# Decoder layer with feed-forward, retention and RWKV-style mixing over prompt and samples

A Trainium2 kernel in raw Bass, and a series of changes to it. Each change is traced through the code, then its result is given.

Each fp32 operand of the large products is split into a high and a low float32r part, ScalarE making the first and VectorE the second, and TensorE sums three matmuls per product in PSUM. The layer normalises, runs feed-forward blocks, then for each of four mixing steps computes projections, one retention head and two RWKV pairs, before merging the outputs. SBUF regions are reused between phases by resetting `place[0]`, and PSUM is one tensor of eight banks. Bass code writes each engine's stream by hand: named steps in `RW_PE`, `RW_ACT`, `RW_DVE` and `RW_POOL` are counted on one semaphore per engine, and `at` turns a step's name and unit number into the count to wait for. The Pool queue brings in the per-step parameters and states and stores the new states under completion semaphores.

## The inputs

The reference program's inputs, by name, type and shape:

~~~text
x_prompt: float32 [1, 256, 2048]
x_sample: float32 [8, 4, 2048]
state_ret: float32 [1, 8, 4, 256, 512]
state_rwkv: float32 [1, 8, 16, 64, 64]
state_shift: float32 [1, 8, 3360]
norm_ffn1: float32 [1, 2048]
ffn1_w_gu: float32 [1, 2048, 11264]
ffn1_w_down: float32 [1, 5632, 2048]
norm_mix: float32 [1, 2048]
w_in: float32 [1, 2048, 13600]
w_ret_o: float32 [1, 2048, 2048]
rwkv_mu: float32 [1, 3360]
rwkv_w0: float32 [1, 1024]
rwkv_w_up: float32 [1, 64, 1024]
rwkv_a0: float32 [1, 1024]
rwkv_a_up: float32 [1, 64, 1024]
rwkv_g_up: float32 [1, 160, 1024]
rwkv_k_k: float32 [1, 1024]
rwkv_k_a: float32 [1, 1024]
rwkv_r_k: float32 [1, 16, 64]
rwkv_ln_w: float32 [1, 1024]
rwkv_ln_b: float32 [1, 1024]
w_rwkv_o: float32 [1, 1024, 2048]
w_out: float32 [1, 2048, 2048]
norm_ffn2: float32 [1, 2048]
ffn2_w_gu: float32 [1, 2048, 11264]
ffn2_w_down: float32 [1, 5632, 2048]
norm_final: float32 [2048]
~~~

## The kernel

This version passes the check below. Parts that the changes do not touch are left out, as marked.

~~~python
from contextlib import ExitStack
import numpy as np
import concourse.bass as bass
from concourse import mybir
F32, F32R = mybir.dt.float32, mybir.dt.float32r
ALU, ACT = mybir.AluOpType, mybir.ActivationFunctionType
P = 128
D = 2048
KT = D // P
FF = 5632
HALF = FF // 2
HT = HALF // P
SEQ, SB, ST = 256, 8, 4
NS = SB * ST
T = SEQ + NS
RH, DK, DV = 4, 256, 512
VT = DV // P
RW = 1024
PAIRS = RW // P
N = 64
CH = 64
BLK = 2048
EPS = 1e-6
GN_EPS = 64e-5
KAPPA = float(np.exp(np.float32(-0.5)))
GATE1 = 160 - P
PP = 3 * P + 3 * SB + 11
C_SHIFT = 3 * P
C_MU = C_SHIFT + 3 * SB
C_W0, C_A0, C_KK, C_KA, C_RK, C_LNW, C_LNB, C_OKA = (C_MU + 3 + n for n in range(8))
RC = 384 + NS + NS + 4
LEVELS = (2, 4, 8, 16, 32)
SLOTS = 4
LOADS, MIX_LOADS = 5, 8
RET_PE = ("v_turned", "k_turned", "scores", "kv0", "kv1", "o_prompt") + tuple(
    f"{w}{b}{e}" for b in range(SB) for w, e in (("cross", ""), ("kv_s", "e"), ("kv_s", "o"))) + ("norm",)
RET_ACT = ("v_out", "k_out", "state0", "state1", "o_prompt_out", "squared", "root")
RET_DVE = ("q_scaled", "masked", "k_owned", "o_sample_out", "done")
RW_PE = ("lora", "kk_sum", "turned", "bonus", "prod_b", "prod_k", "prod_s", "x1") + tuple(
    f"{w}{s}" for s in LEVELS for w in ("y", "d")) + ("nv", "gh") + (
    "upd0", "u1", "upd1", "u2", "upd2", "u3", "upd3", "u_s", "u_s_turned", "upd_s", "out", "mean", "var")
RW_ACT = ("gates", "square", "root", "exps", "turned_out", "eye") + tuple(f"y_out{s}" for s in LEVELS) + (
    "nv_out", "h_out", "us_out", "y_prompt_out", "y_square", "y_root")
RW_DVE = ("shifted", "summed", "kk_max", "abk", "rk", "bonus", "masked_b", "masked_k", "masked_s", "x1") + tuple(
    f"x{s}" for s in LEVELS) + (
    "g_out", "s1", "u1", "s2", "u2", "s3", "u3", "s4", "ub", "s_s", "y", "centred", "done")
RW_POOL = ("lm1",) + tuple(f"lm{s}" for s in LEVELS)
def build(nc, d):
    with ExitStack() as ctx:
        place = [-(-nc.sbuf_base // 32) * 32]
        def sb(name, shape, dt=F32, at=None):
            size = int(np.prod(shape[1:])) * 4
            offset = place[0] if at is None else at
            if at is None:
                place[0] += -(-size // 32) * 32
            return nc.alloc_sbuf_tensor_at("sb_" + name, list(shape), dt, offset=offset)
        def sem(name):
            return ctx.enter_context(nc.semaphore(name))
        psum = ctx.enter_context(nc.psum_tensor("psum", [P, 8, 512], F32))
# ... lines 60 to 137 left out
        vb = sb("vb", [NS, SB, P], at=own_at + 4 * SB * P)
        pt = sb("pt", [P, 4, P])
        qt = sb("qt", [P, 4, P])
        xt = sb("xt", [P, 4, P])
        ym = sb("ym", [P, 4, P])
        ms = sb("ms", [NS, 4, 2, NS])
        lm_s = sb("lm_s", [NS, 2, NS])
        xm_s = sb("xm_s", [NS, 2, NS])
        xt_s = sb("xt_s", [NS, 2, NS])
        ym_s = sb("ym_s", [NS, 2, NS])
        nv = sb("nv", [P, 3, P])
        gm = sb("gm", [P, 3, P])
        hT = sb("hT", [P, 2, P])
        hr = sb("hr", [P, 2, NS])
        um = sb("um", [P, 2, P])
        um_s = sb("um_s", [NS, P])
        st = sb("st", [P, 4, P])
        stt = sb("stt", [P, P])
        us = sb("us", [P, 2, NS])
        ysb = sb("ysb", [P, T])
        yc = sb("yc", [P, T])
        rw_end = place[0]
        print("sbuf ends", ffn_end, ret_end, rw_end, nc.sbuf_usable_end)
        place[0] = mix
        or_hi = sb("or_hi", [P, RH * VT, T], F32R)
        or_lo = sb("or_lo", [P, RH * VT, T], F32R)
        part = sb("part", [P, KT, T])
        place[0] = arena
        ow_hi = sb("ow_hi", [P, PAIRS, T], F32R)
        ow_lo = sb("ow_lo", [P, PAIRS, T], F32R)
        mg_at = mix
        m_hi = sb("m_hi", [P, KT, T], F32R, at=mg_at)
        m_lo = sb("m_lo", [P, KT, T], F32R, at=mg_at + 4 * KT * T)
        gate_m = sb("gate_m", [P, 2, T], at=mix + 12 * KT * T)
        prod_m = sb("prod_m", [P, 2, T], at=mix + 12 * KT * T + 8 * T)
        assert max(ffn_end, ret_end, rw_end, mix + 12 * KT * T + 16 * T) <= nc.sbuf_usable_end
        raw_landed = [sem("raw_landed0"), sem("raw_landed1")]
        hi_made, lo_made = sem("hi_made"), sem("lo_made")
        used = sem("used")
        psum_free = [sem("psum_free0"), sem("psum_free1")]
        loaded, mix_loaded = sem("loaded"), sem("mix_loaded")
        spilled, x_back = sem("spilled"), sem("x_back")
        act_chain, dve_chain = sem("act_chain"), sem("dve_chain")
        x_made = sem("x_made")
        squares, square_used, root_made = sem("squares"), sem("square_used"), sem("root_made")
        normed, normed_hi, normed_lo = sem("normed"), sem("normed_hi"), sem("normed_lo")
        gate_made, gate_used = sem("gate_made"), sem("gate_used")
        hidden, hidden_hi, hidden_lo = sem("hidden"), sem("hidden_hi"), sem("hidden_lo")
        merged, merged_hi, merged_lo = sem("merged"), sem("merged_hi"), sem("merged_lo")
        o_hi, o_lo = sem("o_hi"), sem("o_lo")
        lora_shifted, lora_made = sem("lora_shifted"), sem("lora_made")
        last_made, last_sent = sem("last_made"), sem("last_sent")
        ret_pe, ret_act, ret_dve = sem("ret_pe"), sem("ret_act"), sem("ret_dve")
        rw_pe, rw_act, rw_dve, rw_pool = sem("rw_pe"), sem("rw_act"), sem("rw_dve"), sem("rw_pool")
        rc_landed, pp_landed = sem("rc_landed"), sem("pp_landed")
        s_landed = [sem(f"s_landed{i}") for i in range(SLOTS)]
        s_sent = [sem(f"s_sent{i}") for i in range(SLOTS)]
        s_new = sem("s_new")
        rp_sent, wp_sent, ws_sent = sem("rp_sent"), sem("wp_sent"), sem("ws_sent")
        stored = sem("stored")
        def at(steps, name, unit):
            return unit * len(steps) + (steps.index(name) + 1)
        def is_first(i):
            return isinstance(i, int) and i == 0
        def wait(eng, s, value):
            if not (isinstance(value, int) and value <= 0):
                eng.wait_ge(s, value)
        def loop(eng, count, body):
            body(0)
            if count > 1:
                with eng.Fori(1, count) as i:
                    body(i)
        class Chain:
            def __init__(self, eng, s):
                self.eng, self.s, self.n, self.base = eng, s, 0, 0
            def do(self, ins, wait=True):
                ins.then_inc(self.s, 1)
                self.n += 1
                if wait:
                    self.eng.wait_ge(self.s, self.base + self.n)
            def loop(self, count, body):
                before = self.n
                body(0)
                per = self.n - before
                if count > 1:
                    with self.eng.Fori(1, count) as i:
                        self.base, self.n = i * per, before
                        body(i)
                        assert self.n - before == per, (self.n - before, per)
                    self.base, self.n = 0, before + per * count
        taken = [0, 0]
        def phase(nb, npairs, times):
            b, g = taken
            taken[0] += nb * times
            taken[1] += npairs * times
            return b, g
# ... lines 234 to 242 left out
        DOWN = HT * P // 2
        LORA2 = KT * GATE1
        def units_free_of_retention(eng, i):
            eng.wait_ge(rp_sent, i * 32 + 32)
            for s in s_sent:
                eng.wait_ge(s, i * (16 * SB // SLOTS) + 16 * SB // SLOTS)
        def units_free_of_rwkv(eng, i):
            eng.wait_ge(rw_dve, i * (2 * len(RW_DVE)) + 2 * len(RW_DVE))
            eng.wait_ge(ws_sent, i * 32 + 32)
            eng.wait_ge(wp_sent, i * 64 + 64)
        def mixing_over(eng):
            units_free_of_rwkv(eng, RH - 1)
            eng.wait_ge(last_sent, 16 * (RH + 1))
        def mixed_in(eng, i):
            for s in range(2):
                eng.wait_ge(psum_free[s], i * 5 + (mix_ph[1] // 2 + 5))
# ... lines 259 to 261 left out
            def load(n, first, src, cols=BLK):
                wait(sp, lo_made, n + (first - 1))
                sp.dma_start(raw[:, first % 2, 0:cols], src).then_inc(raw_landed[first % 2], 16)
            def run(ph, times, src, widths):
                def body(i):
                    for j, cols in enumerate(widths):
                        load(i * len(widths), ph[0] + j, src[i, j, :, 0:cols], cols)
                loop(sp, times, body)
            def feed(n, gu, down):
                for f in range(2):
                    run(ffn[n][f][0], HT // 2, gu[f], [BLK] * 4)
                    run(ffn[n][f][1], 4, down[f], [DOWN] * 8)
# ... lines 274 to 285 left out
        def _(pe):
            def products(out, wh, wl, xh, xl, start, stop):
                pe.matmul(out, wh, xh, start=start, stop=False)
                pe.matmul(out, wh, xl, start=False, stop=False)
                return pe.matmul(out, wl, xh, start=False, stop=stop)
# ... lines 291 to 310 left out
            def norm(r):
                for k in range(KT):
                    pe.wait_ge(squares, r * KT + k + 1)
                    pe.matmul(psum[:, 4, 0:T], mean_w[:, :], sq[:, k % 2, :],
                              start=(k == 0), stop=(k == KT - 1)).then_inc(square_used, 1)
            pe.wait_ge(loaded, 16 * LOADS)
            def normed_by(r):
                return lambda k: (normed_lo, r * KT + k + 1)
# ... lines 319 to 322 left out
                    def up(i):
                        pair(i, up_ph, 0, 0, 2, KT, h_hi, h_lo, ready=normed_by(2 * n) if is_first(i) and f == 0 else None)
                        pair(i, up_ph, 2, 1, 2, KT, h_hi, h_lo)
                    loop(pe, HT // 2, up)
                    done = (2 * n + f) * (HT // 2)
                    def down(i):
                        pair(i, down_ph, 0, 0, 4, HT, g_hi, g_lo,
                             ready=(lambda k: (hidden_lo, done + k // 2 + 1)) if is_first(i) else None)
                        pair(i, down_ph, 4, 1, 4, HT, g_hi, g_lo)
# ... lines 332 to 336 left out
            def projections(i):
                ph = (*mix_ph, 18, 10)
                for j in range(8):
                    pair(i, ph, 2 * j, j, 2, KT, h_hi, h_lo)
                for j in range(8, 10):
                    pair(i, ph, 8 + j, j, 1, KT, h_hi, h_lo, widths=(P,))
            def transpose(out, in_, n=P):
                return pe.transpose(out, in_, ident[0:n, 0:n])
            def retention(h):
                def step(mm):
                    mm.then_inc(ret_pe, 1)
                def after(s, steps, name):
                    pe.wait_ge(s, at(steps, name, h))
# ... lines 350 to 394 left out
                for bb in range(SB):
                    slot = bb % SLOTS
                    pe.wait_ge(s_landed[slot], h * (16 * SB // SLOTS) + 16 * (bb // SLOTS + 1))
                    for m in range(VT):
                        for e in range(2):
# ... lines 400 to 413 left out
            def rwkv(p):
                def step(mm):
                    mm.then_inc(rw_pe, 1)
                def after(s, steps, name):
                    pe.wait_ge(s, at(steps, name, p))
                pe.wait_ge(rw_dve, p * len(RW_DVE))
                pe.wait_ge(pp_landed, p * 32 + 32)
                pe.matmul(psum[:, 4, 0:T], pp[0:64, 0:P], lora[0:64, 0, :], start=True, stop=True)
                pe.matmul(psum[:, 5, 0:T], pp[64:P, 0:P], lora[64:P, 0, :], start=True, stop=True)
# ... lines 423 to 437 left out
                for n, s in enumerate((bc, kc)):
                    if n:
                        after(rw_dve, RW_DVE, "bonus")
                    for hd in range(2):
                        r = slice(64 * hd, 64 * hd + 64)
                        for tt in range(2):
                            cols = slice(tt * P, (tt + 1) * P)
                            mm = pe.matmul(psum[:, 4 + 2 * n + hd, tt * 256:tt * 256 + 256], s[r, cols], ar[r, :, cols],
                                           start=True, stop=True, skip_group_check=True)
                    step(mm)
                after(rw_dve, RW_DVE, "masked_b")
                pe.wait_ge(mix_loaded, 16 * MIX_LOADS)
                for hd in range(2):
                    r = slice(64 * hd, 64 * hd + 64)
                    for n, s in enumerate((bc, kc)):
                        c = n * 2 * NS
                        mm = pe.matmul(psum[0:NS, 4 + hd, c:c + 2 * NS], s[r, SEQ:T], ar[r, :, SEQ:T],
                                       start=True, stop=True, skip_group_check=True)
                step(mm)
                after(rw_dve, RW_DVE, "masked_s")
                after(rw_act, RW_ACT, "eye")
                after(rw_pool, RW_POOL, "lm1")
                ev = ident[:, :].rearrange("p (b two) -> p b two", two=2)[:, :, 0]
                for q in range(4):
                    mm = pe.matmul(psum[:, 5, q * 64:(q + 1) * 64], lm[:, q, :], ev, start=True, stop=True)
                for hd in range(2):
# ... lines 464 to 501 left out
                for hd in range(2):
                    v = slice(64 * hd, 64 * hd + 64)
                    for tt in range(2):
                        pe.matmul(psum[:, 5, tt * P + hd * 64:tt * P + hd * 64 + 64], xt[:, 2 * hd + tt, :], nv[:, tt, v],
                                  start=True, stop=True)
                        pe.matmul(psum[v, 6, tt * P:(tt + 1) * P], tok[:, tt, 0, v], xt[:, 2 * hd + tt, :],
                                  start=True, stop=True)
                    pe.matmul(psum[0:NS, 5, 256 + hd * 64:320 + hd * 64], xt_s[:, hd, :], nv[0:NS, 2, v],
# ... lines 510 to 512 left out
                for c in range(4):
                    tt, off = divmod(c * CH, P)
                    r = slice(off, off + CH)
                    if c == 0:
                        after(rw_dve, RW_DVE, "g_out")
                        after(rw_act, RW_ACT, "h_out")
                    else:
                        after(rw_dve, RW_DVE, f"s{c}")
                        step(pe.matmul(psum[r, 4, 0:P], hT[:, tt, r], st[:, c - 1, :], start=True, stop=True))
                        after(rw_dve, RW_DVE, f"u{c}")
                    pe.matmul(psum[:, 7, 0:P], tok[r, tt, 1, :], um[r, tt, :], start=True, stop=False)
                    step(pe.matmul(psum[:, 7, 0:P], tok[r, tt, 2, :], tok[r, tt, 3, :], start=False, stop=True))
                for bb in range(SB):
                    for hd in range(2):
                        v = slice(64 * hd, 64 * hd + 64)
                        mm = pe.matmul(psum[v, 5, bb * 8:bb * 8 + 8], s0[v, bb, :], hr[v, :, bb * ST:(bb + 1) * ST],
                                       start=True, stop=True, skip_group_check=True)
                step(mm)
                after(rw_act, RW_ACT, "us_out")
                step(transpose(psum[0:NS, 6, 0:P], us[:, 0, :]))
                after(rw_dve, RW_DVE, "ub")
                for q in range(2):
                    bs = slice(4 * q, 4 * q + 4)
                    pe.matmul(psum[:, 4 + q, :], tok_s[:, 1, :], ub[:, bs, :], start=True, stop=False)
                    mm = pe.matmul(psum[:, 4 + q, :], tok_s[:, 2, :], vb[:, bs, :], start=False, stop=True)
                step(mm)
                after(rw_dve, RW_DVE, "s4")
                for tt in range(2):
                    for hd in range(2):
                        v = slice(64 * hd, 64 * hd + 64)
                        pe.matmul(psum[v, 7, tt * P:(tt + 1) * P], tok[:, tt, 3, v], qt[:, 2 * hd + tt, :],
                                  start=(tt == 0), stop=False, skip_group_check=True)
                        pe.matmul(psum[v, 7, tt * P:(tt + 1) * P], um[:, tt, v], pt[:, 2 * hd + tt, :],
                                  start=False, stop=False, skip_group_check=True)
                for c in range(1, 4):
                    pe.matmul(psum[:, 7, c * CH:(c + 1) * CH], st[:, c - 1, :], ar[:, 1, c * CH:(c + 1) * CH],
                              start=False, stop=True, skip_group_check=True)
                for hd in range(2):
                    v = slice(64 * hd, 64 * hd + 64)
                    pe.matmul(psum[v, 7, SEQ:T], tok_s[:, 3, v], ms[:, 2 * hd + 1, 1, :], start=False, stop=False,
                              skip_group_check=True)
                    mm = pe.matmul(psum[v, 7, SEQ:T], um_s[:, v], ms[:, 2 * hd, 1, :], start=False, stop=True,
                                   skip_group_check=True)
                step(mm)
                after(rw_dve, RW_DVE, "y")
# ... lines 558 to 560 left out
            pe.wait_ge(lora_made, 1)
            pe.wait_ge(mix_loaded, 16 * MIX_LOADS)
            with pe.Fori(0, RH) as i:
                projections(i)
# ... lines 565 to 582 left out
        def _(act):
            ch = Chain(act, act_chain)
            def split(n, first, cols=BLK):
                slot = first % 2
                act.wait_ge(raw_landed[slot], n * 8 + 16 * (first // 2 + 1))
                wait(act, used, n + (first - 1))
                act.activation(w_hi[:, slot, 0:cols], raw[:, slot, 0:cols], ACT.Copy).then_inc(hi_made, 1)
# ... lines 590 to 608 left out
                    def hidden_part(i):
                        act.wait_ge(hidden, i + (done + 1))
                        act.activation(g_hi[:, bass.ds(i * 2, 2), :], prod[:, :, :], ACT.Copy).then_inc(hidden_hi, 1)
# ... lines 612 to 626 left out
                    def down(i):
                        for j in range(8):
                            split(i * 8, bd + j, DOWN)
# ... lines 630 to 636 left out
            def z_copy(dst, tiles, g, w=P):
# ... lines 638 to 640 left out
                for a in range(tiles):
                    ins = act.activation(sample[:, a, :, 1:], psum[0:w, s + a, SEQ:T].rearrange("p (b t) -> p b t", t=ST),
                                         ACT.Copy)
                    if a < tiles - 1:
                        ch.do(ins, wait=False)
                ins.then_inc(psum_free[g % 2], 1)
            act.wait_ge(spilled, 16)
            act.wait_ge(used, b + 2)
# ... lines 649 to 657 left out
            def projections(i):
                b, g = mix_ph
                def read_out(j):
                    act.wait_ge(used, i * 18 + (b + (2 * j + 2 if j < 8 else 9 + j)))
                    s = 2 * ((g + j) % 2)
                    if j < 3:
# ... lines 664 to 668 left out
                    else:
                        ins = act.activation(vg[:, 1, j - 6, :], psum[:, s, 0:T], ACT.Silu)
                    ins.then_inc(psum_free[(g + j) % 2], 1)
                n = 0
                for j in range(10):
# ... lines 674 to 681 left out
            def retention(h):
                def step(ins):
                    ins.then_inc(ret_act, 1)
                def after(s, steps, name):
                    act.wait_ge(s, at(steps, name, h))
# ... lines 687 to 691 left out
                act.wait_ge(rc_landed, h * 16 + 16)
                act.wait_ge(rp_sent, h * 32)
                for tt in range(2):
                    ch.do(act.activation(k_tok[:, tt, :], psum[:, 7, tt * 256:(tt + 1) * 256], ACT.Copy,
# ... lines 696 to 707 left out
            def rwkv(p):
                def step(ins):
                    ins.then_inc(rw_act, 1)
                def after(s, steps, name):
                    act.wait_ge(s, at(steps, name, p))
# ... lines 713 to 725 left out
                after(rw_pe, RW_PE, "turned")
                ch.do(act.activation(tok[:, :, :, :].rearrange("p a b c -> p a (b c)"), psum[:, 4:6, :], ACT.Copy), wait=False)
                step(act.activation(tok_s[:, :, :].rearrange("p b c -> p (b c)"), psum[0:NS, 6, :], ACT.Copy))
                ch.do(act.activation(xm[:, :, :], ident[:, :].unsqueeze(1).broadcast_to([P, 4, P]), ACT.Copy), wait=False)
                step(act.activation(xm_s[:, :, :], ident[0:NS, 0:NS].unsqueeze(1).broadcast_to([NS, 2, NS]), ACT.Copy))
                for s in LEVELS:
# ... lines 732 to 739 left out
                ch.do(act.activation(hT[:, :, :].rearrange("p a b -> p (a b)"), psum[:, 6, 0:256], ACT.Copy), wait=False)
                ch.do(act.activation(hr[:, 1, :], ar[:, 1, SEQ:T], ACT.Copy), wait=False)
                step(act.activation(hr[:, 0, :], psum[:, 6, 256:256 + NS], ACT.Copy))
                after(rw_pe, RW_PE, "u_s")
# ... lines 744 to 751 left out
            def mix_step(i):
                projections(i)
                retention(i)
                act.wait_ge(ret_dve, at(RET_DVE, "done", i))
                for q in range(2):
                    rwkv(i * 2 + q)
                    act.wait_ge(rw_dve, at(RW_DVE, "done", i * 2 + q))
# ... lines 759 to 767 left out
                def hi_part(i):
                    act.wait_ge(merged, i + 1)
                    act.activation(m_hi[:, bass.ds(i * 2, 2), :], prod_m[:, :, :], ACT.Copy).then_inc(merged_hi, 1)
# ... lines 771 to 788 left out
            def out(i):
                for j in range(4):
                    split(i * 4, w_out_ph[0] + j)
# ... lines 792 to 795 left out
        def _(dve):
            ch = Chain(dve, dve_chain)
            do = ch.do
            def split(n, first, cols=BLK):
                slot = first % 2
                dve.wait_ge(hi_made, n + (first + 1))
                dve.tensor_tensor(w_lo[:, slot, 0:cols], raw[:, slot, 0:cols], w_hi[:, slot, 0:cols].bitcast(F32),
                                  ALU.subtract).then_inc(lo_made, 1)
# ... lines 804 to 806 left out
                def tile(k):
                    out = x[:, k, :] if r == 3 else prod[:, k % 2, :]
                    dve.scalar_tensor_tensor(out=out, in0=x[:, k, :], scalar=gains[:, r, k:k + 1], in1=scale[:, :],
                                             op0=ALU.mult, op1=ALU.mult).then_inc(normed, 1)
# ... lines 811 to 830 left out
                    def product(i):
                        dve.wait_ge(used, i * 4 + (b + 4))
                        dve.wait_ge(gate_made, i + (gates + 1))
                        wait(dve, hidden_lo, i + done)
                        s = 2 * ((g + 1) % 2)
                        dve.tensor_tensor(prod[:, :, :], psum[:, s:s + 2, 0:T], gate[:, :, :], ALU.mult).then_inc(hidden, 1)
                        dve.wait_ge(hidden, i + (done + 1))
                        dve.sem_inc(psum_free[(g + 1) % 2], 1)
                    def low(i):
                        dve.wait_ge(hidden_hi, i + (done + 1))
                        pr = bass.ds(i * 2, 2)
                        dve.tensor_tensor(g_lo[:, pr, :], prod[:, :, :], g_hi[:, pr, :].bitcast(F32),
                                          ALU.subtract).then_inc(hidden_lo, 1)
# ... lines 844 to 856 left out
            def add(times, per, b, g, cols, factor, final):
                def take(i, j):
                    dve.wait_ge(used, i * per + (b + (j + 1) * per // 2))
                    s = 2 * ((g + j) % 2)
                    pr = bass.ds(i * 4 + 2 * j, 2)
                    do(dve.scalar_tensor_tensor(out=x[:, pr, :], in0=psum[:, s:s + 2, 0:T], scalar=factor, in1=x[:, pr, :],
                                                op0=ALU.mult, op1=ALU.add))
                    dve.sem_inc(psum_free[(g + j) % 2], 1)
                    if final:
                        dve.sem_inc(x_made, 1)
                def body(i, tail=True):
                    for j in range(per):
                        split(i * per, b + j, cols)
                        if j == per // 2:
                            take(i, 0)
                    take(i, 1)
                ch.loop(times, body)
            feed(0)
            norm(1)
            b, g = lora_ph
            split(0, b)
            split(0, b + 1)
            split(0, b + 2, LORA2)
            dve.wait_ge(spilled, 16)
            dve.wait_ge(mix_loaded, 16 * MIX_LOADS)
            do(dve.memset(zs[:, :, :, 0:1], 0.0), wait=False)
            do(dve.memset(last[:, :, :], 0.0), wait=False)
            def samples(v):
                return v.rearrange("p (b t) -> p b t", t=ST + 1)
            def shift(out, tmp, z, mu):
                do(dve.tensor_tensor(tmp[:, 0:SEQ], z[:, 0:SEQ], z[:, 1:1 + SEQ], ALU.subtract), wait=False)
                zq = samples(z[:, 1 + SEQ:])
                tq, oq = (v[:, SEQ:T].rearrange("p (b t) -> p b t", t=ST) for v in (tmp, out))
                do(dve.tensor_tensor(tq, zq[:, :, 0:ST], zq[:, :, 1:], ALU.subtract))
                do(dve.scalar_tensor_tensor(out=out[:, 0:SEQ], in0=tmp[:, 0:SEQ], scalar=mu, in1=z[:, 1:1 + SEQ],
                                            op0=ALU.mult, op1=ALU.add), wait=False)
                do(dve.scalar_tensor_tensor(out=oq, in0=tq, scalar=mu, in1=zq[:, :, 1:], op0=ALU.mult, op1=ALU.add))
            for s in range(2):
                dve.wait_ge(psum_free[s], g // 2 + 1)
            for k in range(3):
                w = P if k < 2 else GATE1
                z = zs[0:w, k // 2, k % 2, :]
                do(dve.tensor_copy(samples(z[:, 1 + SEQ:])[:, :, 0], lpk[0:w, k * SB:(k + 1) * SB]))
                shift(rkv[0:w, k, :], shifted[0:w, k, :], z, lpk[0:w, 3 * SB + k:3 * SB + k + 1])
                do(dve.tensor_copy(last[0:w, k, 0:1], z[:, SEQ:SEQ + 1]), wait=False)
                do(dve.tensor_copy(last[0:w, k, 1:], samples(z[:, 1 + SEQ:])[:, :, ST]))
            dve.sem_inc(lora_shifted, 1)
            dve.sem_inc(last_made, 1)
            def projections(i):
# ... lines 906 to 910 left out
                    def times(n, bank, t):
                        do(dve.scalar_tensor_tensor(out=rot[:, n, :], in0=psum[:, bank, 0:T], scalar=factor,
                                                    in1=trig[:, t, :], op0=ALU.mult, op1=ALU.mult), wait=(n == 1))
# ... lines 914 to 929 left out
                mixed_in(dve, i)
                dve.wait_ge(last_sent, i * 16 + 16)
                for a in range(3):
                    for q in range(2):
                        z = zs[:, a, q, :]
                        do(dve.tensor_copy(last[:, 2 * a + q, 0:1], z[:, SEQ:SEQ + 1]), wait=False)
                        do(dve.tensor_copy(last[:, 2 * a + q, 1:], samples(z[:, 1 + SEQ:])[:, :, ST]), wait=(a + q == 3))
                dve.sem_inc(last_made, 1)
            def retention(h):
                def after(s, steps, name):
                    dve.wait_ge(s, at(steps, name, h))
                def step(ins):
                    ins.then_inc(ret_dve, 1)
                dve.wait_ge(rc_landed, h * 16 + 16)
                do(dve.tensor_tensor(q_s[:, 0, :], qk[:, 0, SEQ:T], rc[:, 416:448], ALU.mult), wait=False)
# ... lines 945 to 966 left out
            def rwkv(p, q):
                def after(s, steps, name):
                    dve.wait_ge(s, at(steps, name, p))
                def step(ins):
                    ins.then_inc(rw_dve, 1)
                def c(n):
                    return pp[:, n:n + 1]
                def mul(out, a, b, wait=True):
                    do(dve.tensor_tensor(out, a, b, ALU.mult), wait=wait)
                r_, k_, v_ = (rkv[:, n, :] for n in range(3))
                dve.wait_ge(pp_landed, p * 32 + 32)
                do(dve.tensor_scalar(c(C_OKA), c(C_KA), -1.0, 1.0, ALU.mult, ALU.add), wait=False)
                for a in range(3):
# ... lines 980 to 994 left out
                do(dve.scalar_tensor_tensor(out=ar[:, 0, :], in0=kk[:, :], scalar=-1.0, in1=decays[:, 2, :],
                                            op0=ALU.mult, op1=ALU.mult), wait=False)
                mul(ar[:, 1, :], r_, decays[:, 0, :], wait=False)
                mul(bc[:, :], kk[:, :], wag[:, 1, :])
                mul(kc[:, :], k2[:, :], decays[:, 1, :], wait=False)
# ... lines 1000 to 1002 left out
                step(dve.scalar_tensor_tensor(out=bonus[:, :], in0=psum[:, 7, 0:T], scalar=float(N), in1=v_,
                                              op0=ALU.mult, op1=ALU.mult))
                for n, (name, x1, x2) in enumerate((("b", mt, pt), ("k", nt, qt))):
                    after(rw_pe, RW_PE, f"prod_{name}")
                    for hd in range(2):
                        src = psum[:, 4 + 2 * n + hd, :].rearrange("p (t a i) -> p t a i", t=2, a=2)
                        for a, dst in enumerate((x1, x2)):
                            ins = dve.tensor_tensor(dst[:, 2 * hd:2 * hd + 2, :], src[:, :, a, :],
                                                    tri[:, a, :].unsqueeze(1).broadcast_to([P, 2, P]), ALU.mult)
                            if hd == 1 and a == 1:
                                step(ins)
                            else:
                                do(ins, wait=False)
                after(rw_pe, RW_PE, "prod_s")
                tri2 = tri_s[:, :, :].rearrange("p a i -> p (a i)").unsqueeze(1).broadcast_to([NS, 2, 2 * NS])
                for hd in range(2):
                    ins = dve.tensor_tensor(ms[:, 2 * hd:2 * hd + 2, :, :].rearrange("p a b i -> p a (b i)"),
                                            psum[0:NS, 4 + hd, 0:4 * NS].rearrange("p (a b) -> p a b", a=2), tri2, ALU.mult)
                    step(ins) if hd else do(ins, wait=False)
                after(rw_pool, RW_POOL, "lm1")
                do(dve.tensor_tensor(xt[:, :, :], lm[:, :, :], ident[:, :].unsqueeze(1).broadcast_to([P, 4, P]), ALU.add), wait=False)
                do(dve.tensor_tensor(xt_s[:, :, :], lm_s[:, :, :], ident[0:NS, 0:NS].unsqueeze(1).broadcast_to([NS, 2, NS]),
                                     ALU.add), wait=False)
                after(rw_pe, RW_PE, "x1")
                ev = xm_s[:, :, :].rearrange("p q (b two) -> p q b two", two=2)[:, :, :, 0]
                do(dve.tensor_tensor(ev, ev, psum[0:NS, 5, 256:288].rearrange("p (q b) -> p q b", q=2), ALU.add), wait=False)
                ev = xm[:, :, :].rearrange("p q (b two) -> p q b two", two=2)[:, :, :, 0]
                step(dve.tensor_tensor(ev, ev, psum[:, 5, 0:256].rearrange("p (q b) -> p q b", q=4), ALU.add))
# ... lines 1031 to 1038 left out
                    if s < 32:
                        x2 = xm[:, :, :].rearrange("p q (b two s) -> p q b two s", two=2, s=s)[:, :, :, 0]
                        do(dve.tensor_tensor(x2, x2, psum[:, 6, 0:256].rearrange("p (q b s) -> p q b s", q=4, s=s), ALU.add),
                           wait=False)
                    x2 = xt[:, :, :].rearrange("p q (b two s) -> p q b two s", two=2, s=s)[:, :, :, 1]
                    step(dve.tensor_tensor(x2, x2, psum[:, 7, 0:256].rearrange("p (q b s) -> p q b s", q=4, s=s), ALU.add))
                    after(rw_dve, RW_DVE, f"x{s}")
                after(rw_pe, RW_PE, "gh")
                do(dve.tensor_copy(gm[0:NS, 2, :], psum[0:NS, 5, 256:384]), wait=False)
                do(dve.tensor_copy(um[0:CH, 0, :], psum[0:CH, 5, 0:P]), wait=False)
                step(dve.tensor_copy(gm[:, 0:2, :].rearrange("p a b -> p (a b)"), psum[:, 5, 0:256]))
                for n in range(1, 5):
                    after(rw_pe, RW_PE, f"upd{n - 1}")
                    if n == 1:
                        do(dve.tensor_copy(stt[:, :], psum[:, 7, 0:P]))
                    else:
                        do(dve.tensor_tensor(stt[:, :], psum[:, 7, 0:P], st[:, n - 2, :], ALU.add))
                    step(dve.scalar_tensor_tensor(out=st[:, n - 1, :], in0=stt[:, :], scalar=decays[:, 0, n * CH - 1:n * CH],
                                                  in1=blocks_m[:, :], op0=ALU.mult, op1=ALU.mult))
                    after(rw_dve, RW_DVE, f"s{n}")
                    if n < 4:
                        tt, off = divmod(n * CH, P)
                        rr = slice(off, off + CH)
                        after(rw_pe, RW_PE, f"u{n}")
                        step(dve.tensor_tensor(um[rr, tt, :], psum[rr, 4, 0:P], gm[rr, tt, :], ALU.add))
                after(rw_pe, RW_PE, "u_s_turned")
                do(dve.tensor_tensor(um_s[:, :], psum[0:NS, 6, 0:P], gm[0:NS, 2, :], ALU.add), wait=False)
                own_b = own[:, :].unsqueeze(2).broadcast_to([NS, SB, P])
                mul(vb[:, :, :], tok_s[:, 3, :].unsqueeze(1).broadcast_to([NS, SB, P]), own_b)
                step(dve.tensor_tensor(ub[:, :, :], um_s[:, :].unsqueeze(1).broadcast_to([NS, SB, P]), own_b, ALU.mult))
                after(rw_pe, RW_PE, "upd_s")
                for hd in range(2):
# ... lines 1071 to 1087 left out
            def mix_step(i):
                projections(i)
                retention(i)
                units_free_of_retention(dve, i)
                for q in range(2):
                    rwkv(i * 2 + q, q)
                units_free_of_rwkv(dve, i)
# ... lines 1095 to 1118 left out
                def low(i):
                    dve.wait_ge(merged_hi, i + 1)
                    pr = bass.ds(i * 2, 2)
                    dve.tensor_tensor(m_lo[:, pr, :], prod_m[:, :, :], m_hi[:, pr, :].bitcast(F32),
                                      ALU.subtract).then_inc(merged_lo, 1)
                def body(i):
                    split(i * 4, b)
                    split(i * 4, b + 1)
                    split(i * 4, b + 2, cols)
                    split(i * 4, b + 3, cols)
                    product(i)
                    if n:
                        low(i)
# ... lines 1132 to 1139 left out
        def _(pool):
# ... lines 1141 to 1144 left out
            pool.wait_ge(spilled, 16)
            for dst, src in ((trig, "trig"), (levels_m, "levels_m"), (tri, "tri"), (tri_s, "tri_s"), (own, "own"),
                             (blocks_m, "blocks_m"), (run_m, "run_m"), (lpk, "lpk")):
                pool.dma_start(dst[:], d[src]).then_inc(mix_loaded, 16)
            pool.wait_ge(last_made, 1)
            pool.dma_start(d["last_lora"], last[:, 0:3, :]).then_inc(last_sent, 16)
            pool.wait_ge(mix_loaded, 16 * MIX_LOADS)
            pool.wait_ge(lora_made, 1)
            def move(dst, src, done):
                pool.wait_ge(mix_loaded, 16 * MIX_LOADS)
                pool.dma_start(dst, src).then_inc(done, 16)
            def mix_step(i):
                units_free_of_rwkv(pool, i - 1) if not is_first(i) else None
                move(rc[:, :], d["rc"][i], rc_landed)
                per = 16 * (SB // SLOTS)
                def bring(bb):
                    s = bb % SLOTS
                    wait(pool, s_sent[s], i * per + 16 * (bb // SLOTS))
                    move(s_ret[:, s, :, :], d["s_ret"][i, bb], s_landed[s])
                for bb in range(SLOTS):
                    bring(bb)
                pool.wait_ge(last_made, i + 2)
                move(d["last"][i], last[:, :, :], last_sent)
                for e in range(2):
                    pool.wait_ge(ret_act, at(RET_ACT, f"state{e}", i))
                    move(d["ret_p"][i, e], s_out[:, e, :], rp_sent)
                for bb in range(SB):
                    pool.wait_ge(s_new, i * (2 * SB) + 2 * bb + 2)
                    move(d["ret_s"][i, bb], s_ret[:, bb % SLOTS, :, :], s_sent[bb % SLOTS])
                    if 1 <= bb <= SLOTS:
                        bring(bb - 1 + SLOTS)
                pool.wait_ge(ret_dve, at(RET_DVE, "done", i))
                units_free_of_retention(pool, i)
                for q in range(2):
                    p = i * 2 + q
                    if q:
                        pool.wait_ge(rw_dve, at(RW_DVE, "done", p - 1) if isinstance(p, int) else i * (2 * len(RW_DVE)) + len(RW_DVE))
                        pool.wait_ge(ws_sent, i * 32 + 16)
                        pool.wait_ge(wp_sent, i * 64 + 32)
                    move(pp[:, :], d["pp"][p], pp_landed)
                    move(s0[:, :, :], d["s0"][p], pp_landed)
                    for n, s in enumerate((1,) + LEVELS):
                        if s == 1:
                            pool.wait_ge(rw_dve, at(RW_DVE, "masked_s", p))
                        elif s == 2:
                            pool.wait_ge(rw_dve, at(RW_DVE, "x1", p))
                        else:
                            pool.wait_ge(rw_pe, at(RW_PE, f"y{s // 2}", p))
                        if s <= 2:
                            ins = pool.tensor_tensor(lm_s[:, :, :], ms[:, :, 0, :].rearrange("p (h n) i -> p h n i", n=2)[:, :, 0, :],
                                                     levels_m[0:NS, n, 0:NS].unsqueeze(1).broadcast_to([NS, 2, NS]), ALU.mult)
                        pool.tensor_tensor(lm[:, :, :], mt[:, :, :], levels_m[:, n, :].unsqueeze(1).broadcast_to([P, 4, P]),
                                           ALU.mult).then_inc(rw_pool, 1)
                    pool.wait_ge(rw_dve, at(RW_DVE, "s4", p))
                    for hd in range(2):
                        v = slice(64 * hd, 64 * hd + 64)
                        move(d["rwkv_p"][p, v, :], st[v, 3, v], wp_sent)
                    pool.wait_ge(rw_dve, at(RW_DVE, "s_s", p))
                    move(d["rwkv_s"][p], s0[:, :, :], ws_sent)
            loop(pool, RH, mix_step)
            mixing_over(pool)
            pool.wait_ge(used, w_out_ph[0])
            pool.dma_start(x[:, :, :], d["spill"]).then_inc(x_back, 16)
def consts():
    f = np.float32
    i = np.arange(P)
    j, i = np.meshgrid(i, i, indexing="ij")
    same = (j // CH == i // CH)
    tri = np.stack([same & (j < i), same & (j <= i)], 1)
    lev = np.stack([(j // (2 * s) == i // (2 * s)) & (j % (2 * s) < s) & (i % (2 * s) >= s)
# ... lines 1215 to 1217 left out
    run = np.ones(T)
    run[:SEQ:CH] = 0
    run[SEQ::ST] = 0
    half = DK // 2
    inv = (f(1.0) / (f(10000.0) ** np.linspace(0.0, 1.0, half, dtype=f))).astype(f)
    pos = np.concatenate([np.arange(SEQ), 2048 + np.tile(np.arange(ST), SB)]).astype(f)
# ... lines 1224 to 1235 left out
    return {k: np.ascontiguousarray(v, dtype=f) for k, v in dict(
# ... lines 1237 to 1239 left out
        run_m=np.tile(run, (P, 1)), trig=np.stack([np.cos(ang), np.sin(ang)], 1), rc=rc).items()}
def kernel(**inputs):
# ... lines 1242 to 1244 left out
    def columns(w, widths, blocks):
        k, m = w.shape
        u = w.reshape(k // P, P, m // widths, widths).transpose(2, 1, 0, 3)
        return u.reshape(m // widths, P, blocks, -1).transpose(0, 2, 1, 3)
    def gate_up(w):
        w = w[0].reshape(D, 2, 2, HALF)
        out = np.stack([np.concatenate([columns(w[:, n, f], 2 * P, 2) for n in range(2)], 1) for f in range(2)])
        return out
    def down(w):
        w = w[0].reshape(2, HALF, D)
        return np.stack([columns(w[f], 2 * P, 4).reshape(4, 8, P, -1) for f in range(2)])
# ... lines 1256 to 1282 left out
    def tiles(v):
        return np.moveaxis(v.reshape(*v.shape[:-1], -1, P), (-1, -2), (0, 1))
# ... lines 1285 to 1316 left out
    for name, v in arrays.items():
        v = np.ascontiguousarray(v)
        arrs[f"in_{name}"] = v
        d[name] = nc.dram_tensor(f"in_{name}", v.shape, F32, kind="ExternalInput").ap()
    for name, shape in outs.items():
        d[name] = nc.dram_tensor(f"out_{name}", shape, F32, kind="ExternalOutput").ap()
    d["spill"] = nc.dram_tensor("spill", (P, KT, T), F32).ap()
# ... lines 1324 to 1338 left out
~~~

## The check

Each version is built for the chip and then run in the instruction-level simulator with its race detector on. The run must end, and the outputs must be finite and agree with the reference within bounds. A version can fail by a data race (a PSUM bank conflict among them), a semaphore race, a deadlock, NaN or inf, wrong values, a read of memory that it has not written, or a refusal by the build. The simulator fills memory that was never written with NaN and refuses most reads of bytes that still belong to an earlier tile.

## Change 1, to the kernel above

~~~diff
--- before.py
+++ after.py
@@ -450,8 +450,8 @@
                 for hd in range(2):
                     r = slice(64 * hd, 64 * hd + 64)
                     for n, s in enumerate((bc, kc)):
-                        c = n * 2 * NS
-                        mm = pe.matmul(psum[0:NS, 4 + hd, c:c + 2 * NS], s[r, SEQ:T], ar[r, :, SEQ:T],
+                        c = (2 * hd + n) * 2 * NS
+                        mm = pe.matmul(psum[0:NS, 4, c:c + 2 * NS], s[r, SEQ:T], ar[r, :, SEQ:T],
                                        start=True, stop=True, skip_group_check=True)
                 step(mm)
                 after(rw_dve, RW_DVE, "masked_s")
@@ -520,7 +520,8 @@
                         after(rw_dve, RW_DVE, f"s{c}")
                         step(pe.matmul(psum[r, 4, 0:P], hT[:, tt, r], st[:, c - 1, :], start=True, stop=True))
                         after(rw_dve, RW_DVE, f"u{c}")
-                    pe.matmul(psum[:, 7, 0:P], tok[r, tt, 1, :], um[r, tt, :], start=True, stop=False)
+                    u = gm if c == 0 else um
+                    pe.matmul(psum[:, 7, 0:P], tok[r, tt, 1, :], u[r, tt, :], start=True, stop=False)
                     step(pe.matmul(psum[:, 7, 0:P], tok[r, tt, 2, :], tok[r, tt, 3, :], start=False, stop=True))
                 for bb in range(SB):
                     for hd in range(2):
@@ -542,8 +543,11 @@
                         v = slice(64 * hd, 64 * hd + 64)
                         pe.matmul(psum[v, 7, tt * P:(tt + 1) * P], tok[:, tt, 3, v], qt[:, 2 * hd + tt, :],
                                   start=(tt == 0), stop=False, skip_group_check=True)
-                        pe.matmul(psum[v, 7, tt * P:(tt + 1) * P], um[:, tt, v], pt[:, 2 * hd + tt, :],
-                                  start=False, stop=False, skip_group_check=True)
+                        for c in range(2):
+                            r = slice(64 * c, 64 * c + 64)
+                            u = gm if tt == 0 and c == 0 else um
+                            pe.matmul(psum[v, 7, tt * P + c * CH:tt * P + (c + 1) * CH], u[r, tt, v],
+                                      pt[r, 2 * hd + tt, r], start=False, stop=False, skip_group_check=True)
                 for c in range(1, 4):
                     pe.matmul(psum[:, 7, c * CH:(c + 1) * CH], st[:, c - 1, :], ar[:, 1, c * CH:(c + 1) * CH],
                               start=False, stop=True, skip_group_check=True)
@@ -1014,11 +1018,10 @@
                             else:
                                 do(ins, wait=False)
                 after(rw_pe, RW_PE, "prod_s")
-                tri2 = tri_s[:, :, :].rearrange("p a i -> p (a i)").unsqueeze(1).broadcast_to([NS, 2, 2 * NS])
-                for hd in range(2):
-                    ins = dve.tensor_tensor(ms[:, 2 * hd:2 * hd + 2, :, :].rearrange("p a b i -> p a (b i)"),
-                                            psum[0:NS, 4 + hd, 0:4 * NS].rearrange("p (a b) -> p a b", a=2), tri2, ALU.mult)
-                    step(ins) if hd else do(ins, wait=False)
+                step(dve.tensor_tensor(ms[:, :, :, :].rearrange("p a b i -> p a (b i)"),
+                                       psum[0:NS, 4, 0:8 * NS].rearrange("p (a b) -> p a b", a=4),
+                                       tri_s[:, :, :].rearrange("p a i -> p (a i)").unsqueeze(1).broadcast_to([NS, 4, 2 * NS]),
+                                       ALU.mult))
                 after(rw_pool, RW_POOL, "lm1")
                 do(dve.tensor_tensor(xt[:, :, :], lm[:, :, :], ident[:, :].unsqueeze(1).broadcast_to([P, 4, P]), ALU.add), wait=False)
                 do(dve.tensor_tensor(xt_s[:, :, :], lm_s[:, :, :], ident[0:NS, 0:NS].unsqueeze(1).broadcast_to([NS, 2, NS]),
@@ -1045,7 +1048,6 @@
                     after(rw_dve, RW_DVE, f"x{s}")
                 after(rw_pe, RW_PE, "gh")
                 do(dve.tensor_copy(gm[0:NS, 2, :], psum[0:NS, 5, 256:384]), wait=False)
-                do(dve.tensor_copy(um[0:CH, 0, :], psum[0:CH, 5, 0:P]), wait=False)
                 step(dve.tensor_copy(gm[:, 0:2, :].rearrange("p a b -> p (a b)"), psum[:, 5, 0:256]))
                 for n in range(1, 5):
                     after(rw_pe, RW_PE, f"upd{n - 1}")
~~~

The change puts both heads' sample products in PSUM bank 4 under one masking instruction, splits the `um`-`pt` product by chunk, and replaces the copy into `um[0:CH, 0, :]` with reads of `gm`. Two things are to be checked: whether the four products reach `ms` intact from their columns of bank 4, and whether every reader of chunk 0 takes `gm` rather than `um[0:CH, 0, :]`.

`c = (2 * hd + n) * 2 * NS` gives column offsets 0, 64, 128 and 192, each product 64 wide, so the four occupy disjoint columns of bank 4, and the masking instruction reads them as four groups in the order of `ms`. The stationary operand `s[r, SEQ:T]` lies on partitions 0–63 for `hd` 0 and 64–127 for `hd` 1, which are two row tiles of the array. Both heads write partitions 0–31 of bank 4. The waits stand in front of the loop and the one `step(mm)` stands after it, so nothing orders head 1's first matmul behind head 0's last. The Trainium skill, "PSUM — Partial Sum Buffer", says that different row tiles cannot access one bank at the same time and that software must order them. Disjoint columns give no protection.

For chunk 0, `c == 0` selects `gm` in the state update, and `tt == 0 and c == 0` selects it in the output product. That product's split has the same fault: `u[r, tt, v]` at partitions 0 and 64 writes `psum[v, 7, ...]` twice unordered. It comes later in `rwkv`, so bank 4 collides first.

Verdict: it fails with a data race.

Result: the version failed with a data race.

~~~text
PsumBankConflict: PSUM bank conflict (core 0): PE WRITE(psum) and the earlier PE WRITE(psum) both use PSUM bank 4, partitions 0-31, and nothing orders them: the earlier instruction is PE instruction #7528 and engine PE is only synchronized with PE instructions through #7522. PSUM collision: two Tensor Engine matmuls from different row tiles (stationary operands at SBUF partitions 0 and 64, tiling mode 64x32) write the same PSUM bank quadrant (partitions 0-31 and 0-31) without ordering. The PE array runs different row tiles of one tiling mode concurrently; on trn2 this is NRT error 1004 (PSUM_COLLISION) at 4 or more fp32 columns per matmul and silently wrong sums at 1-2 columns. Order the two with a semaphore wait, or put them on different banks. (neuron-cc's scheduler fences such pairs, in a pass concourse does not run; Tile serializes the accesses to each PSUM bank.)
[cut]
~~~

## Change 2, to the kernel above

~~~diff
--- before.py
+++ after.py
@@ -520,7 +520,8 @@
                         after(rw_dve, RW_DVE, f"s{c}")
                         step(pe.matmul(psum[r, 4, 0:P], hT[:, tt, r], st[:, c - 1, :], start=True, stop=True))
                         after(rw_dve, RW_DVE, f"u{c}")
-                    pe.matmul(psum[:, 7, 0:P], tok[r, tt, 1, :], um[r, tt, :], start=True, stop=False)
+                    u = gm if c == 0 else um
+                    pe.matmul(psum[:, 7, 0:P], tok[r, tt, 1, :], u[r, tt, :], start=True, stop=False)
                     step(pe.matmul(psum[:, 7, 0:P], tok[r, tt, 2, :], tok[r, tt, 3, :], start=False, stop=True))
                 for bb in range(SB):
                     for hd in range(2):
~~~

The change makes the chunk 0 state-update matmul read its moving operand from `gm` instead of `um`, leaving the copy into `um` and its later reader as they were. Two things are to be checked: whether `gm[0:CH, 0, :]` is complete and equal to `um[0:CH, 0, :]` once `g_out` is reached, and whether the output product's later read of `um` stays ordered after the copy.

For `c == 0`, `divmod` gives `tt` = 0 and `off` = 0, so the new operand is `gm[0:64, 0, :]`. The vector engine fills it with `gm[:, 0:2, :]` from `psum[:, 5, 0:256]`; rows 0–63 of its first 128 columns are the same bytes that `um[0:CH, 0, :]` takes from `psum[0:CH, 5, 0:P]`. That `gm` copy is the instruction inside `step`, so its own completion raises `rw_dve` to `g_out`, and PE waits for `g_out` before the matmul. The operand is complete and equal, and it keeps the partitions, 0–63, and the 64 by 128 shape of the old one.

The copy into `um` still runs through `do` with `wait=False`, adding one to `dve_chain`. For `n` = 1 the copy into `stt` is a `do` that waits, and its target includes that earlier increment. The vector engine therefore reaches `s1`, and later `s4`, only after the `um` copy has finished. PE waits for `s4` before it reads `um[:, tt, v]`, so that read finds chunk 0 written.

Verdict: it passes the check.

Result: the version passed the check.

## Change 3, to the kernel above

~~~diff
--- before.py
+++ after.py
@@ -157,7 +157,6 @@
         ysb = sb("ysb", [P, T])
         yc = sb("yc", [P, T])
         rw_end = place[0]
-        print("sbuf ends", ffn_end, ret_end, rw_end, nc.sbuf_usable_end)
         place[0] = mix
         or_hi = sb("or_hi", [P, RH * VT, T], F32R)
         or_lo = sb("or_lo", [P, RH * VT, T], F32R)
@@ -195,6 +194,7 @@
         s_new = sem("s_new")
         rp_sent, wp_sent, ws_sent = sem("rp_sent"), sem("wp_sent"), sem("ws_sent")
         stored = sem("stored")
+        parted = sem("parted")
         def at(steps, name, unit):
             return unit * len(steps) + (steps.index(name) + 1)
         def is_first(i):
@@ -446,7 +446,7 @@
                                            start=True, stop=True, skip_group_check=True)
                     step(mm)
                 after(rw_dve, RW_DVE, "masked_b")
-                pe.wait_ge(mix_loaded, 16 * MIX_LOADS)
+                pe.sem_inc(parted, 1)
                 for hd in range(2):
                     r = slice(64 * hd, 64 * hd + 64)
                     for n, s in enumerate((bc, kc)):
@@ -542,8 +542,11 @@
                         v = slice(64 * hd, 64 * hd + 64)
                         pe.matmul(psum[v, 7, tt * P:(tt + 1) * P], tok[:, tt, 3, v], qt[:, 2 * hd + tt, :],
                                   start=(tt == 0), stop=False, skip_group_check=True)
-                        pe.matmul(psum[v, 7, tt * P:(tt + 1) * P], um[:, tt, v], pt[:, 2 * hd + tt, :],
-                                  start=False, stop=False, skip_group_check=True)
+                        for c in range(2):
+                            r = slice(64 * c, 64 * c + 64)
+                            u = gm if tt == 0 and c == 0 else um
+                            pe.matmul(psum[v, 7, tt * P + c * CH:tt * P + (c + 1) * CH], u[r, tt, v],
+                                      pt[r, 2 * hd + tt, r], start=False, stop=False, skip_group_check=True)
                 for c in range(1, 4):
                     pe.matmul(psum[:, 7, c * CH:(c + 1) * CH], st[:, c - 1, :], ar[:, 1, c * CH:(c + 1) * CH],
                               start=False, stop=True, skip_group_check=True)
@@ -1151,7 +1154,7 @@
             pool.wait_ge(mix_loaded, 16 * MIX_LOADS)
             pool.wait_ge(lora_made, 1)
             def move(dst, src, done):
-                pool.wait_ge(mix_loaded, 16 * MIX_LOADS)
+                pool.sem_inc(parted, 1)
                 pool.dma_start(dst, src).then_inc(done, 16)
             def mix_step(i):
                 units_free_of_rwkv(pool, i - 1) if not is_first(i) else None
~~~

The change splits the `um`-`pt` output product into two 64-row chunks, reads chunk 0 from `gm`, and replaces two `mix_loaded` waits with increments of a new semaphore `parted`. Two things are to be checked: whether the blocks of `pt` outside `pt[r, 2 * hd + tt, r]` are all zero, and whether `parted` can be incremented by both PE and Pool without a semaphore race.

`pt` is the product masked by `tri[:, 1, :]`, and `consts` builds that mask as `same & (j <= i)` with `same` meaning equal `j // CH` and `i // CH`. With `CH` = 64, the two off-diagonal 64 by 64 blocks are zero, so the terms left out are zero and the sum is unchanged. `parted` is created by this diff and only incremented, 8 times by PE and 120 times by Pool; no wait depends on the order.

What decides is where the two chunk matmuls run. For `hd` = 0 and `tt` = 0, `u[r, tt, v]` is stationary on partitions 0–63 at `c` = 0 and on 64–127 at `c` = 1, two row tiles. Both write `psum[v, 7, ...]`, partitions 0–63 of bank 7, in adjoining 64-column ranges, and no wait stands between them. The Trainium skill, "PSUM — Partial Sum Buffer", says that row tiles writing one bank and quadrant together collide, whatever the columns, with an error from 4 fp32 columns up. The product being split used all 128 rows as one tile; the split pair races.

Verdict: it fails with a data race.

Result: the version failed with a data race.

~~~text
PsumBankConflict: PSUM bank conflict (core 0): PE WRITE(psum) and the earlier PE WRITE(psum) both use PSUM bank 7, partitions 0-31, and nothing orders them: the earlier instruction is PE instruction #7648 and engine PE is only synchronized with PE instructions through #7642. PSUM collision: two Tensor Engine matmuls from different row tiles (stationary operands at SBUF partitions 0 and 64, tiling mode 64x64) write the same PSUM bank quadrant (partitions 0-63 and 0-63) without ordering. The PE array runs different row tiles of one tiling mode concurrently; on trn2 this is NRT error 1004 (PSUM_COLLISION) at 4 or more fp32 columns per matmul and silently wrong sums at 1-2 columns. Order the two with a semaphore wait, or put them on different banks. (neuron-cc's scheduler fences such pairs, in a pass concourse does not run; Tile serializes the accesses to each PSUM bank.)
[cut]
~~~

## Change 4, to the kernel above

~~~diff
--- before.py
+++ after.py
@@ -1045,7 +1045,6 @@
                     after(rw_dve, RW_DVE, f"x{s}")
                 after(rw_pe, RW_PE, "gh")
                 do(dve.tensor_copy(gm[0:NS, 2, :], psum[0:NS, 5, 256:384]), wait=False)
-                do(dve.tensor_copy(um[0:CH, 0, :], psum[0:CH, 5, 0:P]), wait=False)
                 step(dve.tensor_copy(gm[:, 0:2, :].rearrange("p a b -> p (a b)"), psum[:, 5, 0:256]))
                 for n in range(1, 5):
                     after(rw_pe, RW_PE, f"upd{n - 1}")
~~~

The change removes the vector-engine copy of chunk 0's rows from PSUM bank 5 into `um[0:CH, 0, :]`, leaving the copies into `gm`. Two things are to be checked: whether the `c == 0` matmul into `psum[:, 7, 0:P]` finds chunk 0's values in `um[0:CH, 0, :]`, and whether the output product's read of `um[:, 0, v]` covers only rows written for the current pair.

After `gh`, chunk 0's rows stand in `psum[0:CH, 5, 0:P]`. From that wait through the `g_out` step the vector engine now issues two copies, into `gm[0:NS, 2, :]` and `gm[:, 0:2, :]`, and both go to `gm`. PE's `c == 0` pass has `tt` = 0 and `r` = 0:64, waits for `g_out` and `h_out`, and reads `um[0:64, 0, :]` as the moving operand. The step counts are unchanged, so PE is released normally. In pair 0 those rows of `um` have not been filled, so the matmul into `psum[:, 7, 0:P]` reads memory that was never written.

The later writes to `um` are `um[rr, tt, :]` for `n` = 1, 2 and 3: rows 64–127 of block 0, then rows 0–63 and 64–127 of block 1. That is three of the four chunks. The output product reads `um[:, tt, v]` over all 128 rows, so its `tt` = 0 pass takes the missing rows too. It waits for `s4`, which lies after `upd0`, so the state update meets the gap first. On a chip both would use values unrelated to chunk 0.

Verdict: it reads memory that it has not written, or goes out of bounds.

Result: the version read memory that it had not written, or went out of bounds.

~~~text
RuntimeError: Attempt to read data for sbuf tensor sb_um_130 (id: 87) accessed memory that's uninitialized
~~~
